# A change to a kernel

A Trainium2 kernel in raw Bass for eight cores. Each change is traced through the code before it is run; then its result is given, and at the end why.

## The inputs

From the reference program:

~~~python
D_MODEL = 1024
BATCH = 16
SEQ = 2048
DEPTH = 1
MOBA_HEADS = 8
MOBA_HEAD_DIM = 64
MOBA_BLOCK = 256
MOBA_TOPK = 3
MOBA_Q_CHUNK = 16
MOBA_WIDTH = MOBA_HEADS * MOBA_HEAD_DIM
DIFF_HEADS = 4
DIFF_HEAD_DIM = 64
DIFF_Q_BLOCK = 128
DIFF_WIDTH = DIFF_HEADS * 2 * DIFF_HEAD_DIM
N_BRANCHES = 2
IN_COLS = 3 * MOBA_WIDTH + 3 * DIFF_WIDTH + N_BRANCHES * D_MODEL
D_FF = -(-8 * D_MODEL // (3 * 256)) * 256
NORM_EPS = 1e-6
SUBLN_EPS = 1e-5
ALIBI_MAX_BIAS = 8.0
NEG = -1e30
def setup_inputs(seed: int = 0) -> dict:
    key = jax.random.key(seed)
    ks = jax.random.split(key, 17)
    L, D = DEPTH, D_MODEL
    def normal(k, shape, scale):
        return jax.random.normal(k, shape, dtype=jnp.float32) * scale
    def gain(k, n):
        return 1.0 + normal(k, (L, n), 0.05)
    return {
        'x': normal(ks[0], (BATCH, SEQ, D), 1.0),
        'norm_mix_pre_g': gain(ks[1], D),
        'w_in': normal(ks[2], (L, D, IN_COLS), D ** -0.5),
        'w_branch_a': normal(ks[3], (L, MOBA_WIDTH, D), MOBA_WIDTH ** -0.5),
        'w_branch_b': normal(ks[4], (L, DIFF_WIDTH, D), DIFF_WIDTH ** -0.5),
        'lam_q1': normal(ks[5], (L, DIFF_HEAD_DIM), 0.1),
        'lam_k1': normal(ks[6], (L, DIFF_HEAD_DIM), 0.1),
        'lam_q2': normal(ks[7], (L, DIFF_HEAD_DIM), 0.1),
        'lam_k2': normal(ks[8], (L, DIFF_HEAD_DIM), 0.1),
        'diff_subln_g': gain(ks[9], 2 * DIFF_HEAD_DIM),
        'w_out': normal(ks[10], (L, D, D), D ** -0.5),
        'norm_mix_post_g': gain(ks[11], D),
        'norm_ffn_pre_g': gain(ks[12], D),
        'w_gate': normal(ks[13], (L, D, D_FF), D ** -0.5),
        'w_up': normal(ks[14], (L, D, D_FF), D ** -0.5),
        'w_down': normal(ks[15], (L, D_FF, D), D_FF ** -0.5),
        'norm_ffn_post_g': gain(ks[16], D),
    }
~~~

## The kernel

This version passes the check below. Parts that the changes do not touch are left out, as marked.

~~~python
import numpy as np
import ml_dtypes
import concourse.bass as bass
import concourse.mybir as mybir
from concourse.bass_utils import run_bass_kernel_spmd
F32 = mybir.dt.float32
BF16 = mybir.dt.bfloat16
AF = mybir.ActivationFunctionType
ALU = mybir.AluOpType
AX = mybir.AxisListType
T = 2048
D = 1024
DFF = 2816
NF = DFF // 128
NFP = NF // 2
NEGM = -30000.0
NPB = 5
MBANK = ((0, 1, 5, 2), (3, 4, 6, 7))
LOWEST = -3.0e38
class Arena:
    def __init__(self, nc, base, top):
        self.nc = nc
        self.ptr = (base + 31) // 32 * 32
        self.top = top
        self.n = 0
    def alloc(self, name, shape, dtype):
        nbytes = 2 if dtype == BF16 else 4
        sz = nbytes
        for s in shape[1:]:
            sz *= s
        off = self.ptr
        self.ptr = (off + sz + 31) // 32 * 32
        assert self.ptr <= self.top, ("SBUF overflow", name, self.ptr, self.top)
        self.n += 1
        return self.nc.alloc_sbuf_tensor_at("%s_%d" % (name, self.n), list(shape), dtype, offset=off)
    def mark(self):
        return self.ptr
    def reset(self, m):
        self.ptr = m
def _alibi_slopes():
    n = 12
    slopes = 2.0 ** (-8.0 * np.arange(1, n + 1) / n)
    diff_idx = np.arange(4) * 3 + 2
    moba_idx = np.setdiff1d(np.arange(n), diff_idx)
    return slopes[moba_idx].astype(np.float32), slopes[diff_idx].astype(np.float32)
# ... lines 46 to 50 left out
    hi = (256 * (pos // 256)).astype(np.float32)
    lo = (pos % 256).astype(np.float32)
# ... lines 53 to 79 left out
def is_diff(g):
    return g % 2 == 0
def head_slot(g):
    return 4 + g // 2 if is_diff(g) else g // 2
class Unit:
    def __init__(self, g, mp, c, n, ch):
        self.g, self.mp, self.c, self.n, self.ch = g, mp, c, n, ch
        self.first, self.last = n == 0, n == c
        self.parts = [(0, 0, 256), (256, 128, 128)] if n == c else [(0, 0, 256), (256, 0, 256)]
        self.width = 384 if n == c else 512
def group_units(g):
    return [Unit(g, mp, c, n, 16 * g + 8 * mp + c) for mp in range(2) for c in range(8) for n in range(c + 1)]
UNITS = [u for g in range(8) for u in group_units(g)]
NU = len(UNITS)
CHUNK_END = [0] * 128
for _i, _u in enumerate(UNITS):
    CHUNK_END[_u.ch] = _i + 1
AHEAD = 2
PARTS = {"q": 4, "k": 4, "v": 8}
SINGLE = ("ks", "gi", "gm", "gr", "mt", "yt", "nt")
EMPTIED_BY_DVE = ("ks", "gi", "gm", "gr", "nt")
def is_pass(step):
    return step[0] in PARTS or step[0] in SINGLE
def pass_key(step):
    return step[:3] if step[0] in PARTS else step
def opens(step):
    return step[0] in SINGLE or (step[0] in PARTS and step[3] == 0)
def closes(step):
    return step[0] in SINGLE or (step[0] in PARTS and step[3] == PARTS[step[0]] - 1)
def proj(kind, g, c):
    return [(kind, g, c, p) for p in range(PARTS[kind])]
def guard(g, a, qts):
    return [("gr", g, a, qt, pc) for qt in qts for pc in range(qt // 4 + 1)]
def spread(steps, lo, hi):
    return [(lo + (hi - lo) * i / len(steps), st) for i, st in enumerate(steps)]
def early_steps():
    slots = [[] for _ in range(32)]
    passes = [proj(kind, 0, c) for c in range(4) for kind in "qk"] + [proj("v", 0, c) for c in range(4)]
    for i, steps in enumerate(passes):
        slots[i if i < 8 else 2 * i - 8] += steps
    for half, lo, hi in ((0, 5, 13), (1, 14, 30)):
        steps = guard(0, 0, range(8 * half, 8 * half + 8))
        for i, st in enumerate(steps):
            slots[lo + (hi - lo) * i // len(steps)].append(st)
        slots[hi].append(("nm", 0, 0, half))
        slots[hi + 1].append(("mt", 0, 0, half))
    return slots
EARLY_SLOTS = early_steps()
EARLY = [st for slot in EARLY_SLOTS for st in slot]
class Pass:
    def __init__(self, eng, bank, prev):
        self.eng, self.bank, self.prev, self.number = eng, bank, prev, 0
def columns(n):
    return 0.0035 + 0.000416 * n
class Schedule:
    SEM, TO_PSUM = 0.10, 0.27
    ACT_LEAD, DVE_LEAD, READY = 0.31, 1.14, 0.02
    PROJ_EARLY, OTHER_EARLY = 11.06, 29.0
    def __init__(self, first):
        self.first = first
        self.order, self.table, self.count = [], {}, {"act": 0, "dve": 0}
        self.pe, self.busy = 0.0, {"act": 0.0, "dve": 0.0, "pool": 0.0}
        self.done = {("nm", -1, 0, 0): 0.0}
        self.free, self.holder = {5: 0.0, 6: 0.0, 7: 0.0}, {5: None, 6: None, 7: None}
        self.later = []
        if not first:
            self.take_early()
    def register(self, step, bank):
        key = pass_key(step)
        eng = "dve" if step[0] in EMPTIED_BY_DVE else "act"
        self.table[key] = Pass(eng, bank, self.holder[bank])
        self.holder[bank] = key
    def number(self, step):
        n = self.table[pass_key(step)]
        self.count[n.eng] += 1
        n.number = self.count[n.eng]
    def take_early(self):
        bank = 7
        for step in EARLY:
            if is_pass(step):
                if opens(step):
                    bank = 13 - bank
                    self.register(step, bank)
                if closes(step):
                    self.number(step)
                    self.done[pass_key(step)] = 0.0
            else:
                self.done[step] = 0.0
        for half in range(2):
            self.done["rows", 0, 0, half] = 0.0
    def needs(self, step):
        kind = step[0]
        if kind == "qk":
            u = UNITS[step[1]]
            out = [("exp", step[1] - 3)] if step[1] >= 3 else []
            return out + ([("rows", u.g, u.mp, u.c // 4)] if u.n == 0 else [])
        if kind == "pv":
            u = UNITS[step[1]]
            out = [("exp", step[1]), ("v", u.g, u.n // 2)]
            return out + ([("fin", u.ch - 2)] if u.first and u.ch >= 2 else [])
        if kind in PARTS:
            _, g, c, part = step
            if part:
                return []
            out = [("qk" if kind != "v" else "pv", 72 * (g - 1) - 1)] if g >= 2 else []
            return out + [("nt", r) for r in range(4 * c, 4 * c + 4) if self.first] + [("wsl", g)]
        if kind == "ks":
            return [("hs", 7)] if self.first else []
        if kind == "gi":
            return [("ks", step[1]), ("q", step[1], step[3]), ("bias", step[1])]
        if kind == "gm":
            return [("gi",) + step[1:]]
# ... lines 192 to 210 left out
    def start(self, step):
        t = self.pe
        for key in self.needs(step):
            if key not in self.done:
                return None
            t = max(t, self.done[key])
        return max(t, min(self.free.values())) if opens(step) else t
    def after(self, eng, t, dur):
        self.busy[eng] = max(self.busy[eng], t) + dur
        return self.busy[eng] + self.SEM
    def bias_rows(self, g):
        done = self.done
        if 2 <= g < 8 and ("mt", g - 1, 0, 1) in done and ("qk", 72 * (g - 1) - 1) in done:
            done["bias", g] = max(done["mt", g - 1, 0, 1], done["qk", 72 * (g - 1) - 1]) + 4.5
    def place(self, step):
        self.order.append(step)
        done, kind, t = self.done, step[0], self.start(step)
# ... lines 228 to 256 left out
        else:
# ... lines 258 to 267 left out
            if closes(step):
                self.number(step)
                dur = {"q": 1.19, "k": 1.19, "v": 0.6, "mt": 0.27, "yt": 0.6, "gr": 0.155 + 0.00105 * width,
                       "ks": 0.3, "nt": 1.03}.get(kind, 0.69)
                end = self.after(n.eng, self.pe + self.TO_PSUM, dur)
                self.free[n.bank] = end
                done[pass_key(step)] = self.after(n.eng, 0.0, 0.55) if kind == "ks" else end
                if kind == "mt":
                    done[("rows",) + step[1:]] = end + 3.6
                    if step[2:] == (0, 1):
                        self.bias_rows(step[1] + 1)
                if kind == "nt":
                    done["read", step[1]] = self.pe
    def queues(self):
        done = self.done
        qs = {name: [] for name in ("nx", "nt", "hs", "proj", "gate", "gr", "yt", "qk", "pv")}
        for g in range(8):
            done["wsl", g] = 0.0
        if self.first:
            qs["nx"] = [(-99, ("nx", r)) for r in range(16)]
            qs["nt"] = [(-99, ("nt", r)) for r in range(16)]
            qs["hs"] = [(2 * n, ("hs", n)) for n in range(8)]
            done["wsl", 0], done["wsl", 1], done["bias", 0], done["bias", 1] = 16.0, 30.0, 28.0, 60.0
            qs["proj"] += [(-8, st) for c in range(4) for kind in "qkv" for st in proj(kind, 0, c)]
        else:
            done["wsl", 1], done["bias", 0], done["bias", 1] = 8.0, 0.0, 4.0
        for g in range(8):
            at = 72 * (g - 1)
            if g >= 1:
                qk = [st for c in range(4) for kind in "qk" for st in proj(kind, g, c)]
                qs["proj"] += spread(qk, at + 0.5, at + 29.85)
                qs["proj"] += spread([st for c in range(4) for st in proj("v", g, c)], at + 29.85, at + 66.71)
            if not is_diff(g):
                qs["gate"].append((at + 3.2, ("ks", g)))
                for a, lag in ((0, 37.3), (1, 41.8)):
                    for i, c in enumerate((2, 3)):
                        qs["gate"] += [(at + lag + 0.9 * i, ("gi", g, a, c)), (at + lag + 2.2 + 0.9 * i, ("gm", g, a, c))]
            for a in range(2):
                if g == 0 and a == 0 and not self.first:
                    continue
                begin = -60 if g == 0 and a == 0 else at + 36.0 if a == 0 else at + 72.1
                for half, lo, hi in ((0, 0.0, 11.0), (1, 11.0, 35.5)):
                    steps = guard(g, a, range(8 * half, 8 * half + 8))
                    qs["gr"] += spread(steps, begin + lo, begin + hi) if begin > -60 else [(-6, st) for st in steps]
                    qs["gr"] += [(begin + hi, ("nm", g, a, half)), (begin + hi + 1.6, ("mt", g, a, half))]
            lag = 6.3 if is_diff(g) else 3.3
            qs["yt"] += [(at + 72 + (36 + (b + 1) * (2 * b + 3) if b < 3 else 72) + lag, ("yt", g, b)) for b in range(4)]
        qs["gate"].sort(key=lambda p: p[0])
        qs["yt"].sort(key=lambda p: p[0])
        qs["yt"].pop()
        qs["qk"] = [(i - AHEAD, ("qk", i)) for i in range(NU)]
        qs["pv"] = [(i, ("pv", i)) for i in range(NU)]
        return qs
    def rank(self, name, step, late):
        if step[0] == "mt":
            return 100
        if name == "nt":
            return 90
        if name == "qk":
            return late + (50 if self.busy["act"] - self.pe < self.ACT_LEAD else 5)
        if name == "gr":
            return late + (35 if self.busy["dve"] - self.pe < self.DVE_LEAD else 3.2)
        return late + 40 if name == "pv" else late + 30 if name in ("gate", "yt") else 0.88 * late + 10
    def beside(self, qs, i):
# ... lines 332 to 334 left out
        if qs["nx"]:
            r = qs["nx"][0][1][1]
            waiting = qs["nt"] and ("hn", qs["nt"][0][1][1]) in self.done
            if (r < 2 or ("nt", r - 2) in self.table) and not (6 + 2.7 * r > self.pe + 3 and waiting):
                self.place(qs["nx"].pop(0)[1])
                moved = True
# ... lines 341 to 350 left out
        qs = self.queues()
# ... lines 352 to 385 left out
SCHEDULES = [Schedule(True).run(), Schedule(False).run()]
# ... lines 387 to 406 left out
def ffn_steps(early):
    return ffn_order(0, False) + ffn_order(1, early)
def row_loads(nseq):
    out = []
    for seq in range(nseq):
        out += [("o", seq, k) for k in range(16)]
        for half in range(2):
            if seq + 1 < nseq:
                out += [("n", seq + 1, 8 * half + k) for k in range(8)]
            out += [("f", seq, 8 * half + k) for k in range(8)]
    return out
def build(nseq=2):
    nc = bass.Bass("TRN2", target_bir_lowering=False)
    def din(name, shape, dt=F32):
        return nc.dram_tensor(name, list(shape), dt, kind="ExternalInput").ap()
# ... lines 422 to 440 left out
    y = nc.dram_tensor("y", [nseq, T, D], F32, kind="ExternalOutput").ap()
    x1s = nc.dram_tensor("x1s", [nseq, T, D], F32).ap()
    w_in_r = w_in.rearrange("(kc p) n -> p kc n", p=128)
    w_in_r4 = w_in.rearrange("(kc p) (a n) -> p kc a n", p=128, n=128)
# ... lines 445 to 451 left out
    ps = nc.alloc_psum_tensor("ps", [128, 8, 512], F32)
# ... lines 453 to 460 left out
    XIN = [ar.alloc("xin", [128, D], F32) for _ in range(3)]
    junk = ar.alloc("junk", [128, D], BF16)
    SSN, SSO, SSH, SSF = ([ar.alloc(nm, [128, 2], F32) for _ in range(4)] for nm in ("ssn", "sso", "ssh", "ssf"))
    TST = [ar.alloc("tst", [128, D], F32) for _ in range(2)]
    GB = ar.alloc("gain_ffn", [128, D], F32)
    norm_mark = ar.mark()
    HN = [ar.alloc("hn", [128, D], BF16) for _ in range(2)]
    GA = ar.alloc("gain_mix", [128, D], F32)
    norm_end = ar.mark()
    ar.reset(norm_mark)
    WSL = [ar.alloc("wsl", [128, 8, 384], BF16)]
# ... lines 472 to 478 left out
    REG = [ar.alloc("reg", [128, 8, T], BF16) for _ in range(2)]
# ... lines 480 to 484 left out
    WGU = [ar.alloc("wgu", [128, 8, 512], BF16) for _ in range(2)]
    sg_mark = ar.mark()
    SG = [ar.alloc("sg", [128, 512], F32) for _ in range(2)]
    ar.reset(wgu_mark)
    QK = [[ar.alloc("qk", [128, T], BF16) for _ in range(4)]]
    assert ar.mark() == sg_mark
    VV = [ar.alloc("vv", [128, 16, 130], BF16)]
# ... lines 492 to 494 left out
    PBF = [ar.alloc("pbf", [128, 512], BF16) for _ in range(NPB)]
# ... lines 496 to 499 left out
    YG = [ar.alloc("yg", [128, 16, 128], BF16) for _ in range(2)]
# ... lines 501 to 504 left out
    ind = [ar.alloc("ind", [65, 512], BF16) for _ in range(4)]
# ... lines 506 to 519 left out
    WM = [ar.alloc("wm", [128, 24, 128], BF16) for _ in range(2)]
    XFIRST = XIN + TST
# ... lines 522 to 526 left out
    HNF = [ar.alloc("hn_first", [128, D], BF16) for _ in range(2)]
    GAF = ar.alloc("gain_first", [128, D], F32)
    ar.reset(work)
    mT = ar.alloc("mT", [128, 8, T], BF16)
    SA = [ar.alloc("sa", [128, 512], F32) for _ in range(2)]
    SB_ = [ar.alloc("sb", [128, 512], F32) for _ in range(2)]
    assert ar.mark() <= merge_end
    TA = [TST[0][:, 512 * i:512 * i + 512] for i in range(2)]
    TB = [TST[1][:, 512 * i:512 * i + 512] for i in range(2)]
    FFN = [ffn_steps(seq + 1 < nseq) for seq in range(nseq)]
    PLAN = [SCHEDULES[min(seq, 1)] for seq in range(nseq)]
    BASE = [{"act": sum(p.count["act"] for p in PLAN[:seq]), "dve": sum(p.count["dve"] for p in PLAN[:seq])}
            for seq in range(nseq + 1)]
    LOADS = row_loads(nseq)
    LOAD = {what: i for i, what in enumerate(LOADS)}
    sem = nc.alloc_semaphore
# ... lines 543 to 555 left out
    s_hn = sem("normed_rows")
    s_tr = sem("transposed")
    s_trc = sem("transposes_copied")
    s_vv1 = sem("ones_beside_v")
    s_wsl = [sem("group_weights_%d" % i) for i in range(2)]
    s_qkx = [sem("bias_rows_%d" % i) for i in range(2)]
    s_pact = sem("passes_done_for_act")
    s_pdve = sem("passes_done_for_dve")
    s_eact = sem("passes_emptied_by_act")
    s_edve = sem("passes_emptied_by_dve")
# ... lines 566 to 569 left out
    s_qk = sem("scores")
# ... lines 571 to 604 left out
    def all_end(e):
        e.drain().then_inc(s_bar, 1)
        e.wait_ge(s_bar, 5)
    def rows_landed(what, seq, k):
        if what == "n" and seq == 0:
            return XFIRST[k], s_xf[k], 16
        i = LOAD[(what, seq, k)]
        return XIN[i % 3], s_x[i % 3], 16 * (i // 3 + 1)
    def rows_loaded(e, what, seq, k):
        rows, sem_, value = rows_landed(what, seq, k)
        e.wait_ge(sem_, value)
        return rows
    def rows_used(e, i):
        what, seq, k = LOADS[i]
        n = 16 * seq + k + 1
        if what == "n":
            e.wait_ge(s_hn, n)
        else:
            e.wait_ge(s_ot if what == "o" else s_pt, 3 * n)
    def stored(e, sems, seq, k):
        e.wait_ge(sems[k % 2], 16 * (8 * seq + k // 2 + 1))
    def pair(n):
        return 2 * (n % 3)
    def pair_reading(seq, n):
        if n < 16:
            return s_ot, 3 * (16 * seq + n) + 2
        half, r = divmod(n - 16, 52)
        if r < 44:
            return s_act, 44 * (2 * seq + half) + r + 1
        return s_pt, 3 * (16 * seq + 8 * half + r - 44) + 2
    def emptied(e, seq, key):
        e.wait_ge(*emptying(seq, key))
    def emptying(seq, key):
        n = PLAN[seq].table[key]
        return (s_eact if n.eng == "act" else s_edve), BASE[seq][n.eng] + n.number
    def made(e, seq, key):
        e.wait_ge(*making(seq, key))
    def making(seq, key):
        n = PLAN[seq].table[key]
        return (s_pact if n.eng == "act" else s_pdve), BASE[seq][n.eng] + n.number
    def down_read(e, seq, t):
        e.wait_ge(s_pt, 3 * (16 * (seq - 1) + t) + 2)
    def transposed(e, sems, seq, k):
        e.wait_ge(sems, 16 * (seq - 1) + k + 1)
    def accumulators(ch):
        return ps[:, 3 + ch % 2, :].rearrange("p (t d) -> p t d", t=2)
    def program_pe(e):
        def norm_transposes(seq, k, bank):
            psb = ps[:, bank, :].bitcast(BF16)
            hn = HNF if seq == 0 else HN
            for kc in range(8):
                ins = e.transpose(out=psb[:, kc * 128:(kc + 1) * 128], in_=hn[k % 2][:, kc * 128:(kc + 1) * 128],
                                  identity=ident[:])
                if kc == 0:
                    ins._wait_ge(s_hn, 16 * seq + k + 1)
            return ins
        def y_transposes(seq, g, b, bank):
            psb = ps[:, bank, :].bitcast(BF16)
            for t in range(4):
                ins = e.transpose(out=psb[:, t * 128:(t + 1) * 128], in_=YG[g % 2][:, 4 * b + t, :], identity=ident[:])
                if t == 0 and is_diff(g):
                    ins._wait_ge(s_dy, 32 * seq + 8 * (g // 2) + 2 * b + 2)
                elif t == 0:
                    ins._wait_ge(s_fin, 128 * seq + 16 * g + 8 + 2 * b + 2)
            return ins
        def out_transposes(seq, k):
            kk = 16 * seq + k
            psb = ps[:, 6 + k % 2, :].bitcast(BF16)
            if k >= 2:
                e.wait_ge(s_ftc, kk - 1)
            for kc in range(8):
                ins = e.transpose(out=psb[:, kc * 128:(kc + 1) * 128], in_=HN[k % 2][:, kc * 128:(kc + 1) * 128],
                                  identity=ident[:])
                if kc == 0:
                    ins._wait_ge(s_fhn, kk + 1)
            ins.then_inc(s_ftr, 1)
        def scores(seq, what):
# ... lines 682 to 689 left out
            for j, (col, q0, nq) in enumerate(u.parts):
# ... lines 691 to 695 left out
                if u.last:
                    ins = e.matmul(ps[:, sb, col:col + 128], lhsT=ident[:], rhs=negtri[:], start=False, stop=True)
            ins.then_inc(s_qk, 1)
        def weighted_sum(seq, what):
            u = UNITS[what]
            us = seq * NU + what
            chs = 128 * seq + u.ch
            pb = PBF[us % NPB]
            acc = accumulators(u.ch)
            v0, w = (0, 129) if is_diff(u.g) else ((0, 65), (65, 65))[u.mp]
            if u.mp == 0 and u.n == u.c and u.c % 2 == 0:
                emptied(e, seq, ("v", u.g, u.c // 2))
            if what == 0:
                e.wait_ge(s_vv1, 12 * seq + 5)
            if what == 72:
                e.wait_ge(s_vv1, 12 * seq + 12)
            if seq >= 1 and u.ch < 2 and u.first:
                down_read(e, seq, 14 + u.ch % 2)
            if u.first and chs >= 2:
                e.wait_ge(s_fin, chs - 1)
            begun = not u.first
            for j, (col, q0, nq) in enumerate(u.parts):
                for t in range(q0 // 128, 2):
                    pc = col + t * 128 - q0
                    ins = e.matmul(acc[:, t, 0:w], lhsT=pb[:, pc:pc + 128],
                                   rhs=VV[u.g % 2][:, 2 * u.n + j, v0:v0 + w], start=not begun,
                                   stop=u.last and j == t, skip_group_check=True)
# ... lines 723 to 726 left out
        def attention_pass(seq, step):
# ... lines 728 to 739 left out
            if kind in ("q", "k"):
                _, _, c, part = step
                if part == 0:
                    if g == 0 and seq == 0:
                        emptied(e, 0, ("nt", 4 * c + 3))
                    elif g == 0:
                        transposed(e, s_trc, seq, 4 * c + 3)
                    if kind == "q" and c == 0:
                        e.wait_ge(s_wsl[p], 48 * (4 * seq + g // 2 + 1))
                w0 = 0 if kind == "q" else 128
                for kc in (2 * part, 2 * part + 1):
                    ins = e.matmul(ps[:, bank, :], lhsT=w[:, kc, w0:w0 + 128], rhs=hT[:, kc, c * 512:(c + 1) * 512],
                                   start=(kc == 0), stop=(kc == 7))
                    if kc == 0 and free:
                        ins._wait_ge(*free)
            elif kind == "v":
                _, _, c, part = step
                i = part // 2
                tt = 4 * c + i
                for kc in range(4 * (part % 2), 4 * (part % 2) + 4):
                    ins = e.matmul(ps[:, bank, i * 128:(i + 1) * 128], lhsT=hT[:, kc, tt * 128:(tt + 1) * 128],
                                   rhs=w[:, kc, 256:384], start=(kc == 0), stop=(kc == 7))
                    if part == 0 and kc == 0 and free:
                        ins._wait_ge(*free)
            elif kind == "ks":
                e.wait_ge(s_wsl[p], 48 * (4 * seq + g // 2 + 1))
                e.wait_ge(s_hs, 10 * (seq + 1))
                for kc in range(8):
                    for h in range(2):
                        ins = e.matmul(ps[:, bank, 0:8], lhsT=w[:, kc, 128:256], rhs=hsx[:, h, kc, :],
                                       start=(kc == 0 and h == 0), stop=(kc == 7 and h == 1))
                        if kc == 0 and h == 0 and free:
                            ins._wait_ge(*free)
            elif kind == "gi":
                _, _, a, c = step
                if g == 1 and a == 0 and c == 2:
                    e.wait_ge(s_vv1, 12 * seq + 12)
                    e.wait_ge(s_ac, 32 * (seq + 1))
                if c == 2:
                    e.wait_ge(s_ks, 8 * seq + 2 * (g // 2) + a + 1)
                if a == 0 and c == 2:
                    e.wait_ge(s_qkx[p], 64 * (4 * seq + g // 2 + 1))
                if a == 0:
                    emptied(e, seq, ("q", g, c))
                ins = e.matmul(ps[0:72, bank, :], lhsT=diffw[a][:, :], rhs=QK[p][a][0:72, c * 512:(c + 1) * 512],
                               start=True, stop=True)
                if free:
                    ins._wait_ge(*free)
            elif kind == "gm":
                _, _, a, c = step
                if free:
                    e.wait_ge(*free)
                for hh in range(2):
                    cs = slice(hh * 256, (hh + 1) * 256)
# ... lines 794 to 797 left out
            elif kind == "gr":
# ... lines 799 to 813 left out
                if free:
                    ins._wait_ge(*free)
                if diagonal:
                    ins = e.matmul(ps[:, bank, k1 - 512 * pc - 128:k1 - 512 * pc], lhsT=negtri[:], rhs=ident[:],
                                   start=False, stop=True)
            elif kind == "yt":
                if free:
                    e.wait_ge(*free)
                ins = y_transposes(seq, g, step[2], bank)
            elif kind == "nt":
                if free:
                    e.wait_ge(*free)
                ins = norm_transposes(seq, step[1], bank)
            else:
                _, _, a, hf = step
                if free:
                    e.wait_ge(*free)
                if g == 0 and a == 0 and hf == 0:
                    e.wait_ge(s_vv1, 12 * seq + 5)
                ins = e.transpose(out=ps[0:80, bank, :].bitcast(BF16)[:, 0:128], in_=nmax[a][:, hf, :],
                                  identity=ident[:])
                ins._wait_ge(s_nm, 3 * (2 * (16 * seq + 2 * g + a) + hf + 1))
            if closes(step):
                ins.then_inc(s_pact if n.eng == "act" else s_pdve, 1)
        e.wait_ge(s_ident, 16)
        for seq in range(nseq):
            hT, yT = REG[seq % 2], REG[1 - seq % 2]
            for step in PLAN[seq].order:
# ... lines 842 to 845 left out
                elif is_pass(step):
                    attention_pass(seq, step)
            e.wait_ge(s_exp, NU * (seq + 1))
            e.wait_ge(s_eact, BASE[seq + 1]["act"])
            e.wait_ge(s_edve, BASE[seq + 1]["dve"])
            for step in range(33):
                if step < 32:
# ... lines 853 to 946 left out
    def row_scale(e, src, k, ring, s_done, s_source, value):
        ss = ring[k % 4]
        ins = e.activation(out=junk[:], in_=src, func=AF.Square, accum_out=ss[:, 0:1])
        ins._wait_ge(s_source, value)
        ins.then_inc(s_done, 1)
        ins = e.activation(out=ss[:, 1:2], in_=ss[:, 0:1], func=AF.Ln, scale=1.0 / D, bias=epsD[:, 0:1])
        ins._wait_ge(s_done, 3 * k + 1)
        ins.then_inc(s_done, 1)
        ins = e.activation(out=ss[:, 1:2], in_=ss[:, 1:2], func=AF.Exp, scale=-0.5)
        ins._wait_ge(s_done, 3 * k + 2)
        ins.then_inc(s_done, 1)
    def program_act(e):
        e.wait_ge(s_cset, 3)
        def norm_scale(seq, k):
            kk = 16 * seq + k
            if kk >= 4:
                e.wait_ge(s_hn, kk - 3)
            rows, s_rows, landed = rows_landed("n", seq, k)
            row_scale(e, rows[:], kk, SSN, s_rs, s_rows, landed)
        def norm_copy(seq, k, bank):
            ins = e.activation(out=REG[seq % 2][:, :, k * 128:(k + 1) * 128],
                               in_=ps[:, bank, :].bitcast(BF16).rearrange("p (k t) -> p k t", k=8), func=AF.Copy)
            ins._wait_ge(s_tr, 16 * (seq - 1) + k + 1)
            ins.then_inc(s_trc, 1)
        def y_copy(seq, g, b, bank):
            return e.activation(out=REG[1 - seq % 2][:, head_slot(g), b * 512:(b + 1) * 512],
                                in_=ps[:, bank, :].bitcast(BF16)[:, 0:512], func=AF.Copy)
        def out_rows_scale(seq, k):
            kk = 16 * seq + k
            row_scale(e, TST[k % 2][:], kk, SSH, s_frs, s_ot, 3 * kk + 3)
        def out_copy(seq, k):
            ins = e.activation(out=REG[seq % 2][:, :, k * 128:(k + 1) * 128],
                               in_=ps[:, 6 + k % 2, :].bitcast(BF16).rearrange("p (k t) -> p k t", k=8), func=AF.Copy)
            ins._wait_ge(s_ftr, 16 * seq + k + 1)
            ins.then_inc(s_ftc, 1)
# ... lines 982 to 1009 left out
        for seq in range(nseq):
            for step in PLAN[seq].order:
# ... lines 1012 to 1017 left out
                elif kind == "qk":
# ... lines 1019 to 1022 left out
                    ins = e.activation(out=PBF[us % NPB][:, 0:w], in_=ps[:, us % 3, 0:w], func=AF.Exp)
                    ins._wait_ge(s_qk, us + 1)
                    ins.then_inc(s_exp, 1)
                elif kind == "fb":
# ... lines 1027 to 1031 left out
                    for t in range(2):
                        ins = e.activation(out=dSQ[:, t, :], in_=dY[:, 2 * c + t, :], func=AF.Square,
                                           accum_out=dSS[f % 2][:, t:t + 1])
                        if t == 0:
                            ins._wait_ge(s_fin, 128 * seq + ch + 1)
                        ins.then_inc(s_dq, 1)
                    ins = e.activation(out=dRS[f % 4][:], in_=dSS[f % 2][:], func=AF.Ln, scale=1.0 / 128,
# ... lines 1039 to 1096 left out
    def rows_out(e, src_banks, ss, gain, resid, k, s_done, s_scaled):
        tst = TST[k % 2]
        for hf in range(2):
            ins = e.scalar_tensor_tensor(out=tst[:, hf * 512:(hf + 1) * 512], in0=ps[:, src_banks + hf, :],
                                         scalar=ss[:, 1:2], in1=gain[:, hf * 512:(hf + 1) * 512],
                                         op0=ALU.mult, op1=ALU.mult)
            if hf == 0:
                ins._wait_ge(s_scaled, 3 * k + 3)
            ins.then_inc(s_done, 1)
        ins = e.tensor_tensor(out=tst[:], in0=tst[:], in1=resid, op=ALU.add)
        ins._wait_ge(s_done, 3 * k + 2)
        ins.then_inc(s_done, 1)
    def program_dve(e):
# ... lines 1110 to 1112 left out
        def first_constants():
            for sl in range(2):
                e.memset(pmax[sl][:], LOWEST).then_inc(s_vv1, 1)
                e.memset(nmax[sl][:], 0.0).then_inc(s_vv1, 1)
            e.memset(VV[0][:, :, 0:130:129], 1.0).then_inc(s_vv1, 1)
        def second_constants():
            e.memset(VV[1][:, :, 0:130:129], 1.0).then_inc(s_vv1, 1)
            for sl in range(2):
                e.memset(diffw[sl][:], 0.0).then_inc(s_vv1, 1)
            for i in range(4):
                e.memset(ind[i][64:65, :], 1.0).then_inc(s_vv1, 1)
        def norm_rows(seq, k):
            kk = 16 * seq + k
            if seq == 0:
                x_k, gain, hn = XFIRST[k], GAF, HNF[k % 2]
            else:
                x_k, gain, hn = XIN[LOAD[("n", seq, k)] % 3], GA, HN[k % 2]
            if k == 0:
                e.wait_ge(s_ga, 16 * (2 * seq + 1))
            if k >= 2 and seq == 0:
                made(e, 0, ("nt", k - 2))
            elif k >= 2:
                transposed(e, s_tr, seq, k - 2)
            elif seq > 0:
                e.wait_ge(s_ftr, 16 * seq - 1 + k)
            ins = e.scalar_tensor_tensor(out=hn[:], in0=x_k[:], scalar=SSN[kk % 4][:, 1:2], in1=gain[:],
                                         op0=ALU.mult, op1=ALU.mult)
            ins._wait_ge(s_rs, 3 * kk + 3)
            ins.then_inc(s_hn, 1)
# ... lines 1142 to 1154 left out
        def out_rows_norm(seq, k):
            kk = 16 * seq + k
            if k == 0:
                e.wait_ge(s_gb, 16 * (2 * seq + 1))
            if k >= 2:
                e.wait_ge(s_ftr, kk - 1)
            ins = e.scalar_tensor_tensor(out=HN[k % 2][:], in0=TST[k % 2][:], scalar=SSH[kk % 4][:, 1:2], in1=GB[:],
                                         op0=ALU.mult, op1=ALU.mult)
            ins._wait_ge(s_frs, 3 * kk + 3)
            ins.then_inc(s_fhn, 1)
        def negated_maxima(seq, step):
            _, g, a, b = step
            m = 2 * (16 * seq + 2 * g + a) + b
            rm = rmax[a][:, 8 * b:8 * b + 8]
            ins = e.tensor_reduce(out=rm, in_=pmax[a][:, 8 * b:8 * b + 8, :], axis=AX.X, op=ALU.max)
            ins._wait_ge(*emptying(seq, ("gr", g, a, 8 * b + 7, 2 * b + 1)))
            ins.then_inc(s_nm, 1)
            ins = e.tensor_scalar(out=nmax[a][:, b, 0:8], in0=rm, scalar1=-1.0, scalar2=None, op0=ALU.mult)
            ins._wait_ge(s_nm, 3 * m + 1)
            ins.then_inc(s_nm, 1)
            ins = e.scalar_tensor_tensor(out=nmax[a][:, b, 8:16], in0=rm, scalar=-1.0, in1=nmax[a][:, b, 0:8],
                                         op0=ALU.mult, op1=ALU.subtract)
            ins._wait_ge(s_nm, 3 * m + 2)
            ins.then_inc(s_nm, 1)
        def empty_pass(seq, step):
# ... lines 1180 to 1211 left out
            else:
# ... lines 1213 to 1217 left out
                ins.then_inc(s_edve, 1)
        def finish_chunk(seq, ch):
            g, mp, c = ch // 16, (ch % 16) // 8, ch % 8
            chs = 128 * seq + ch
# ... lines 1222 to 1226 left out
            ins = e.reciprocal(out=r[:], in_=acc[:, :, lc])
            ins._wait_ge(s_pv, seq * NU + CHUNK_END[ch])
            ins.then_inc(s_rl, 1)
            if not is_diff(g):
# ... lines 1231 to 1242 left out
            else:
# ... lines 1244 to 1253 left out
                ins._wait_ge(s_dl, f + 1)
                e.scalar_tensor_tensor(out=dY[:, 2 * c + 1, :], in0=acc[:, 1, 1:129],
                                       scalar=rlam[c % 2][:, 1:2], in1=dY[:, 2 * c + 1, :],
                                       op0=ALU.mult, op1=ALU.add).then_inc(s_fin, 1)
        first_constants()
        for seq in range(nseq):
            second_constants()
            e.wait_ge(s_vv1, 12 * (seq + 1))
            for step in PLAN[seq].order:
                kind = step[0]
                if kind == "nx":
# ... lines 1265 to 1311 left out
            for entry in FFN[seq]:
# ... lines 1313 to 1319 left out
                elif kind == "es":
                    e.wait_ge(s_gu, 176 * (seq + 1))
                    e.wait_ge(s_act, 88 * (seq + 1))
                    e.wait_ge(s_hn, 16 * (seq + 2))
                    first_constants()
                    e.wait_ge(s_vv1, 12 * (seq + 1) + 5)
                elif kind == "early" and what[0] == "nm":
                    negated_maxima(seq + 1, what)
                elif kind == "early" and is_pass(what):
# ... lines 1329 to 1353 left out
                e.wait_ge(s_dn, 16 * (seq + 1))
        all_end(e)
    def program_pool(e):
        def group_weights(g):
            a0 = 12 + g // 2 if is_diff(g) else g // 2
            for i3 in range(3):
                e.dma_start(out=WSL[g % 2][:, :, i3 * 128:(i3 + 1) * 128],
                            in_=w_in_r4[:, :, a0 + 4 * i3, :]).then_inc(s_wsl[g % 2], 16)
        def next_weights(seq, g):
            made(e, seq, ("v", g - 2, 3))
            if not is_diff(g):
                made(e, seq, ("ks", g - 2))
            group_weights(g)
        def merge_weights(j):
            wm, js = WM[j % 2], 128 * j
            e.dma_start(out=wm[:, 0:4, :], in_=w_a_r[:, :, js:js + 128]).then_inc(s_wm[j % 2], 16)
            e.dma_start(out=wm[:, 4:8, :], in_=w_b_r[:, :, js:js + 128]).then_inc(s_wm[j % 2], 16)
            e.dma_start(out=wm[:, 8:16, :], in_=w_in_r[:, :, 3072 + js:3072 + js + 128]).then_inc(s_wm[j % 2], 16)
            e.dma_start(out=wm[:, 16:24, :], in_=w_in_r[:, :, 4096 + js:4096 + js + 128]).then_inc(s_wm[j % 2], 16)
        def gate_up_weights(fp):
            w = WGU[fp % 2]
            e.dma_start(out=w[:, :, 0:256], in_=w_gate_r[:, :, 256 * fp:256 * fp + 256]).then_inc(s_wgu[fp % 2], 16)
            e.dma_start(out=w[:, :, 256:512], in_=w_up_r[:, :, 256 * fp:256 * fp + 256]).then_inc(s_wgu[fp % 2], 16)
        def diff_outputs(seq, g):
            if g >= 2:
                made(e, seq, ("yt", g - 2, 3))
            for c in range(8):
                f = 32 * seq + 8 * (g // 2) + c
                ins = e.tensor_tensor(out=dYG[c % 2][:], in0=dY[:, 2 * c:2 * c + 2, :],
                                      in1=gsub[:].unsqueeze(1).to_broadcast([128, 2, 128]), op=ALU.mult)
                ins._wait_ge(s_fin, 128 * seq + 16 * g + 8 + c + 1)
                ins.then_inc(s_dg, 1)
                e.wait_ge(s_dg, f + 1)
                ins = e.tensor_tensor(out=YG[g % 2][:, 2 * c:2 * c + 2, :], in0=dYG[c % 2][:],
                                      in1=dRS[f % 4][:].unsqueeze(2).to_broadcast([128, 2, 128]), op=ALU.mult)
                ins._wait_ge(s_drs, 2 * f + 2)
                ins.then_inc(s_dy, 1)
        group_weights(0)
        e.wait_ge(s_hn, 8)
        for seq in range(nseq):
            e.wait_ge(s_dn, 16 * seq)
            group_weights(1)
            next_weights(seq, 2)
            e.wait_ge(s_ac, 32 * (seq + 1))
            diff_outputs(seq, 0)
# ... lines 1399 to 1409 left out
            diff_outputs(seq, 6)
            e.wait_ge(s_pv, seq * NU + 504)
            gate_up_weights(0)
            gate_up_weights(1)
# ... lines 1414 to 1426 left out
            if seq + 1 < nseq:
                e.wait_ge(s_hn, 16 * (seq + 2))
                e.wait_ge(s_tr, 16 * (seq + 1))
                group_weights(0)
        all_end(e)
    def program_sp(e):
        def bias_rows(seq, g):
            hA, hB = (8 + g // 2, 8 + g // 2) if is_diff(g) else (g - 1, g)
            q = QK[g % 2]
            if g >= 2:
                e.wait_ge(s_qk, seq * NU + 72 * (g - 1))
            for i, src in enumerate((c_qx[hA], c_qx[hB])):
                e.dma_start(out=q[i][64:80, :], in_=src).then_inc(s_qkx[g % 2], 16)
            for i, src in enumerate((c_kx[hA], c_kx[hB])):
                e.dma_start(out=q[2 + i][64:82, :], in_=src).then_inc(s_qkx[g % 2], 16)
        def max_rows(seq, g, a, hf):
            emptied(e, seq, ("mt", g, a, hf))
            for r in range(2):
                e.dma_start(out=QK[g % 2][a][80 + r:81 + r, hf * 1024:(hf + 1) * 1024].rearrange("o (t p) -> o t p", p=128),
                            in_=mrow[a][hf][8 * r:8 * r + 8, :]).then_inc(s_md[g % 2][a][hf], 16)
        def first_rows(k):
            e.dma_start(out=XFIRST[k][:], in_=x[0, k * 128:(k + 1) * 128, :]).then_inc(s_xf[k], 16)
        def load_rows(what, seq, k):
            i = LOAD[(what, seq, k)]
            if i >= 3:
                rows_used(e, i - 3)
            else:
                e.wait_ge(s_hn, 16)
            if what == "f":
                stored(e, s_os, seq, k)
            src = x1s if what == "f" else x
            e.dma_start(out=XIN[i % 3][:], in_=src[seq, k * 128:(k + 1) * 128, :]).then_inc(s_x[i % 3], 16)
        first_rows(0)
        e.dma_start(out=GAF[:], in_=g_pre.partition_broadcast(128)).then_inc(s_ga, 16)
        e.dma_start(out=ident[:], in_=c_ident).then_inc(s_ident, 16)
        for k in range(1, 6):
            first_rows(k)
        e.dma_start(out=negtri[:], in_=c_negtri).then_inc(s_negtri, 16)
        bias_rows(0, 0)
        for k in range(6, 16):
            first_rows(k)
        e.dma_start(out=lamt[:], in_=lamv.partition_broadcast(128)).then_inc(s_lamt, 16)
        for seq in range(nseq):
# ... lines 1470 to 1531 left out
def GU_USE(seq, half, fp):
    per = (6, 5)[fp % 2]
    return per * (2 * seq + half) + fp // 2 + 1
# ... lines 1535 to 1558 left out
~~~

## The check

Each version is built for the chip and then run in the instruction-level simulator with its race detector on. The run must end, and the outputs must be finite and agree with the reference within bounds. A version can fail by a data race, a semaphore race, a deadlock, NaN or inf, wrong values, a read of memory that it has not written, or a refusal by the build. The simulator fills memory that was never written with NaN and refuses most reads of bytes that still belong to an earlier tile.

## Change 1, to the kernel above

~~~diff
--- before.py
+++ after.py
@@ -133,10 +133,13 @@
     return 0.0035 + 0.000416 * n
 class Schedule:
     SEM, TO_PSUM = 0.10, 0.27
-    ACT_LEAD, DVE_LEAD, READY = 0.31, 1.14, 0.02
-    PROJ_EARLY, OTHER_EARLY = 11.06, 29.0
+    PLACES = {True: (0.317, 1.56, 0.012, 23.136, 39.177, -0.179, 30.398, 63.033, 36.0, 71.935, 6.738, 31.512, 36.597, 40.001),
+              False: (0.273, 1.341, 0.009, 26.821, 41.385, 3.672, 38.37, 56.447, 42.332, 66.575, 6.894, 22.702, 39.679, 12.361)}
     def __init__(self, first):
         self.first = first
+        (self.ACT_LEAD, self.DVE_LEAD, self.READY, self.PROJ_EARLY, self.OTHER_EARLY, self.QK_FROM, self.QK_TO, self.V_TO,
+         guard_a, guard_b, self.GUARD_HALF, self.GUARD_SPAN, mask_a, mask_b) = self.PLACES[first]
+        self.GUARD_FROM, self.MASK_LAG = (guard_a, guard_b), (mask_a, mask_b)
         self.order, self.table, self.count = [], {}, {"act": 0, "dve": 0}
         self.pe, self.busy = 0.0, {"act": 0.0, "dve": 0.0, "pool": 0.0}
         self.done = {("nm", -1, 0, 0): 0.0}
@@ -144,6 +147,9 @@
         self.later = []
         if not first:
             self.take_early()
+            self.busy["act"], self.busy["dve"], self.free[5] = 2.0, 5.1, 3.5
+            done = self.done
+            done["acc", 0], done["acc", 1] = 0.0, 3.5
     def register(self, step, bank):
         key = pass_key(step)
         eng = "dve" if step[0] in EMPTIED_BY_DVE else "act"
@@ -176,6 +182,8 @@
         if kind == "pv":
             u = UNITS[step[1]]
             out = [("exp", step[1]), ("v", u.g, u.n // 2)]
+            if u.first and u.ch < 2 and not self.first:
+                out.append(("acc", u.ch))
             return out + ([("fin", u.ch - 2)] if u.first and u.ch >= 2 else [])
         if kind in PARTS:
             _, g, c, part = step
@@ -273,7 +281,7 @@
                 self.free[n.bank] = end
                 done[pass_key(step)] = self.after(n.eng, 0.0, 0.55) if kind == "ks" else end
                 if kind == "mt":
-                    done[("rows",) + step[1:]] = end + 3.6
+                    done[("rows",) + step[1:]] = end + 3.9
                     if step[2:] == (0, 1):
                         self.bias_rows(step[1] + 1)
                 if kind == "nt":
@@ -287,7 +295,7 @@
             qs["nx"] = [(-99, ("nx", r)) for r in range(16)]
             qs["nt"] = [(-99, ("nt", r)) for r in range(16)]
             qs["hs"] = [(2 * n, ("hs", n)) for n in range(8)]
-            done["wsl", 0], done["wsl", 1], done["bias", 0], done["bias", 1] = 16.0, 30.0, 28.0, 60.0
+            done["wsl", 0], done["wsl", 1], done["bias", 0], done["bias", 1] = 22.0, 60.0, 24.0, 60.0
             qs["proj"] += [(-8, st) for c in range(4) for kind in "qkv" for st in proj(kind, 0, c)]
         else:
             done["wsl", 1], done["bias", 0], done["bias", 1] = 8.0, 0.0, 4.0
@@ -295,18 +303,18 @@
             at = 72 * (g - 1)
             if g >= 1:
                 qk = [st for c in range(4) for kind in "qk" for st in proj(kind, g, c)]
-                qs["proj"] += spread(qk, at + 0.5, at + 29.85)
-                qs["proj"] += spread([st for c in range(4) for st in proj("v", g, c)], at + 29.85, at + 66.71)
+                qs["proj"] += spread(qk, at + self.QK_FROM, at + self.QK_TO)
+                qs["proj"] += spread([st for c in range(4) for st in proj("v", g, c)], at + self.QK_TO, at + self.V_TO)
             if not is_diff(g):
                 qs["gate"].append((at + 3.2, ("ks", g)))
-                for a, lag in ((0, 37.3), (1, 41.8)):
+                for a, lag in enumerate(self.MASK_LAG):
                     for i, c in enumerate((2, 3)):
                         qs["gate"] += [(at + lag + 0.9 * i, ("gi", g, a, c)), (at + lag + 2.2 + 0.9 * i, ("gm", g, a, c))]
             for a in range(2):
                 if g == 0 and a == 0 and not self.first:
                     continue
-                begin = -60 if g == 0 and a == 0 else at + 36.0 if a == 0 else at + 72.1
-                for half, lo, hi in ((0, 0.0, 11.0), (1, 11.0, 35.5)):
+                begin = -60 if g == 0 and a == 0 else at + self.GUARD_FROM[a]
+                for half, lo, hi in ((0, 0.0, self.GUARD_HALF), (1, self.GUARD_HALF, self.GUARD_SPAN)):
                     steps = guard(g, a, range(8 * half, 8 * half + 8))
                     qs["gr"] += spread(steps, begin + lo, begin + hi) if begin > -60 else [(-6, st) for st in steps]
                     qs["gr"] += [(begin + hi, ("nm", g, a, half)), (begin + hi + 1.6, ("mt", g, a, half))]
@@ -556,7 +564,9 @@
     s_hn = sem("normed_rows")
     s_tr = sem("transposed")
     s_trc = sem("transposes_copied")
+    s_ind = sem("indicator_ones")
     s_vv1 = sem("ones_beside_v")
+    s_wf = [sem("first_weights_%d" % i) for i in range(3)]
     s_wsl = [sem("group_weights_%d" % i) for i in range(2)]
     s_qkx = [sem("bias_rows_%d" % i) for i in range(2)]
     s_pact = sem("passes_done_for_act")
@@ -646,6 +656,8 @@
         e.wait_ge(s_pt, 3 * (16 * (seq - 1) + t) + 2)
     def transposed(e, sems, seq, k):
         e.wait_ge(sems, 16 * (seq - 1) + k + 1)
+    def weights_landed(e, seq, g):
+        e.wait_ge(s_wsl[g % 2], 48 * (4 * seq + g // 2 + g % 2))
     def accumulators(ch):
         return ps[:, 3 + ch % 2, :].rearrange("p (t d) -> p t d", t=2)
     def program_pe(e):
@@ -706,9 +718,9 @@
             if u.mp == 0 and u.n == u.c and u.c % 2 == 0:
                 emptied(e, seq, ("v", u.g, u.c // 2))
             if what == 0:
-                e.wait_ge(s_vv1, 12 * seq + 5)
+                e.wait_ge(s_vv1, 8 * seq + 5)
             if what == 72:
-                e.wait_ge(s_vv1, 12 * seq + 12)
+                e.wait_ge(s_vv1, 8 * seq + 8)
             if seq >= 1 and u.ch < 2 and u.first:
                 down_read(e, seq, 14 + u.ch % 2)
             if u.first and chs >= 2:
@@ -744,8 +756,10 @@
                         emptied(e, 0, ("nt", 4 * c + 3))
                     elif g == 0:
                         transposed(e, s_trc, seq, 4 * c + 3)
-                    if kind == "q" and c == 0:
-                        e.wait_ge(s_wsl[p], 48 * (4 * seq + g // 2 + 1))
+                    if c == 0 and seq == 0 and g == 0:
+                        e.wait_ge(s_wf["qk".index(kind)], 16)
+                    elif kind == "q" and c == 0:
+                        weights_landed(e, seq, g)
                 w0 = 0 if kind == "q" else 128
                 for kc in (2 * part, 2 * part + 1):
                     ins = e.matmul(ps[:, bank, :], lhsT=w[:, kc, w0:w0 + 128], rhs=hT[:, kc, c * 512:(c + 1) * 512],
@@ -754,6 +768,8 @@
                         ins._wait_ge(*free)
             elif kind == "v":
                 _, _, c, part = step
+                if c == 0 and part == 0 and seq == 0 and g == 0:
+                    e.wait_ge(s_wf[2], 16)
                 i = part // 2
                 tt = 4 * c + i
                 for kc in range(4 * (part % 2), 4 * (part % 2) + 4):
@@ -762,7 +778,7 @@
                     if part == 0 and kc == 0 and free:
                         ins._wait_ge(*free)
             elif kind == "ks":
-                e.wait_ge(s_wsl[p], 48 * (4 * seq + g // 2 + 1))
+                weights_landed(e, seq, g)
                 e.wait_ge(s_hs, 10 * (seq + 1))
                 for kc in range(8):
                     for h in range(2):
@@ -772,15 +788,14 @@
                             ins._wait_ge(*free)
             elif kind == "gi":
                 _, _, a, c = step
-                if g == 1 and a == 0 and c == 2:
-                    e.wait_ge(s_vv1, 12 * seq + 12)
+                if g == 1 and c == 2:
+                    e.wait_ge(s_vv1, 8 * seq + 8)
+                    e.wait_ge(s_ind, 4 * (seq + 1))
                     e.wait_ge(s_ac, 32 * (seq + 1))
                 if c == 2:
                     e.wait_ge(s_ks, 8 * seq + 2 * (g // 2) + a + 1)
-                if a == 0 and c == 2:
                     e.wait_ge(s_qkx[p], 64 * (4 * seq + g // 2 + 1))
-                if a == 0:
-                    emptied(e, seq, ("q", g, c))
+                emptied(e, seq, ("q", g, c))
                 ins = e.matmul(ps[0:72, bank, :], lhsT=diffw[a][:, :], rhs=QK[p][a][0:72, c * 512:(c + 1) * 512],
                                start=True, stop=True)
                 if free:
@@ -829,7 +844,7 @@
                 if free:
                     e.wait_ge(*free)
                 if g == 0 and a == 0 and hf == 0:
-                    e.wait_ge(s_vv1, 12 * seq + 5)
+                    e.wait_ge(s_vv1, 8 * seq + 5)
                 ins = e.transpose(out=ps[0:80, bank, :].bitcast(BF16)[:, 0:128], in_=nmax[a][:, hf, :],
                                   identity=ident[:])
                 ins._wait_ge(s_nm, 3 * (2 * (16 * seq + 2 * g + a) + hf + 1))
@@ -1119,8 +1134,6 @@
             e.memset(VV[1][:, :, 0:130:129], 1.0).then_inc(s_vv1, 1)
             for sl in range(2):
                 e.memset(diffw[sl][:], 0.0).then_inc(s_vv1, 1)
-            for i in range(4):
-                e.memset(ind[i][64:65, :], 1.0).then_inc(s_vv1, 1)
         def norm_rows(seq, k):
             kk = 16 * seq + k
             if seq == 0:
@@ -1258,7 +1271,7 @@
         first_constants()
         for seq in range(nseq):
             second_constants()
-            e.wait_ge(s_vv1, 12 * (seq + 1))
+            e.wait_ge(s_vv1, 8 * (seq + 1))
             for step in PLAN[seq].order:
                 kind = step[0]
                 if kind == "nx":
@@ -1322,7 +1335,7 @@
                     e.wait_ge(s_act, 88 * (seq + 1))
                     e.wait_ge(s_hn, 16 * (seq + 2))
                     first_constants()
-                    e.wait_ge(s_vv1, 12 * (seq + 1) + 5)
+                    e.wait_ge(s_vv1, 8 * (seq + 1) + 5)
                 elif kind == "early" and what[0] == "nm":
                     negated_maxima(seq + 1, what)
                 elif kind == "early" and is_pass(what):
@@ -1354,16 +1367,17 @@
                 e.wait_ge(s_dn, 16 * (seq + 1))
         all_end(e)
     def program_pool(e):
-        def group_weights(g):
+        def group_weights(g, s_w):
             a0 = 12 + g // 2 if is_diff(g) else g // 2
             for i3 in range(3):
                 e.dma_start(out=WSL[g % 2][:, :, i3 * 128:(i3 + 1) * 128],
-                            in_=w_in_r4[:, :, a0 + 4 * i3, :]).then_inc(s_wsl[g % 2], 16)
+                            in_=w_in_r4[:, :, a0 + 4 * i3, :]).then_inc(s_w[i3], 16)
         def next_weights(seq, g):
             made(e, seq, ("v", g - 2, 3))
             if not is_diff(g):
                 made(e, seq, ("ks", g - 2))
-            group_weights(g)
+            e.wait_ge(s_qk, seq * NU + 72 * (g - 2) + 16)
+            group_weights(g, [s_wsl[g % 2]] * 3)
         def merge_weights(j):
             wm, js = WM[j % 2], 128 * j
             e.dma_start(out=wm[:, 0:4, :], in_=w_a_r[:, :, js:js + 128]).then_inc(s_wm[j % 2], 16)
@@ -1388,11 +1402,14 @@
                                       in1=dRS[f % 4][:].unsqueeze(2).to_broadcast([128, 2, 128]), op=ALU.mult)
                 ins._wait_ge(s_drs, 2 * f + 2)
                 ins.then_inc(s_dy, 1)
-        group_weights(0)
+        group_weights(0, s_wf)
         e.wait_ge(s_hn, 8)
         for seq in range(nseq):
             e.wait_ge(s_dn, 16 * seq)
-            group_weights(1)
+            group_weights(1, [s_wsl[1]] * 3)
+            for i in range(4):
+                e.memset(ind[i][64:65, :], 1.0).then_inc(s_ind, 1)
+            e.wait_ge(s_ind, 4 * (seq + 1))
             next_weights(seq, 2)
             e.wait_ge(s_ac, 32 * (seq + 1))
             diff_outputs(seq, 0)
@@ -1427,7 +1444,7 @@
             if seq + 1 < nseq:
                 e.wait_ge(s_hn, 16 * (seq + 2))
                 e.wait_ge(s_tr, 16 * (seq + 1))
-                group_weights(0)
+                group_weights(0, [s_wsl[0]] * 3)
         all_end(e)
     def program_sp(e):
         def bias_rows(seq, g):
@@ -1459,11 +1476,13 @@
         first_rows(0)
         e.dma_start(out=GAF[:], in_=g_pre.partition_broadcast(128)).then_inc(s_ga, 16)
         e.dma_start(out=ident[:], in_=c_ident).then_inc(s_ident, 16)
-        for k in range(1, 6):
+        for k in range(1, 5):
             first_rows(k)
         e.dma_start(out=negtri[:], in_=c_negtri).then_inc(s_negtri, 16)
         bias_rows(0, 0)
-        for k in range(6, 16):
+        for k in range(5, 16):
+            if k in (5, 7, 9):
+                e.wait_ge(s_wf[(k - 5) // 2], 16)
             first_rows(k)
         e.dma_start(out=lamt[:], in_=lamv.partition_broadcast(128)).then_inc(s_lamt, 16)
         for seq in range(nseq):
~~~

### Trace

1. The diff, hunk by hunk.
- `PLACES` replaces the class constants: 14 numbers per schedule for leads, projection spread, guard starts and mask lags.
- `__init__` for the second schedule: start values for `busy`, `free[5]`, `done["acc", 0/1]`.
- `needs("pv")`: an `("acc", ch)` key for ch 0 and 1.
- Rows delay 3.6 to 3.9; first `wsl` and `bias` times.
- `queues`: spreads taken from the table, mask lags per a.
- New semaphores `s_ind` and `s_wf[3]`; helper `weights_landed`.
- PE: `s_vv1` counts from 12 to 8 per sequence; first q, k, v wait on `s_wf`; `gi` waits widened.
- DVE: the four `ind` memsets are removed.
- Pool: `group_weights` takes its semaphores, `next_weights` gains an `s_qk` wait, and Pool writes `ind[i][64:65, :]`.
- SP: row loads 5, 7 and 9 wait on `s_wf`.

2. Does the tuple unpack? The targets are 8 attributes (ACT_LEAD to V_TO), `guard_a, guard_b`, GUARD_HALF, GUARD_SPAN, `mask_a, mask_b`: 14. The True tuple has 14 values, ending 36.597 and 40.001; the False tuple has 14, ending 39.679 and 12.361. `queues` reads the same names. Closed.

3. Is `("acc", ch)` ever missing, stalling the scheduler? It is asked only when `not self.first`, and `done["acc", 0], done["acc", 1]` are set in `__init__` for that case, before `run`. Bank 5 is a key of `free`. Closed.

4. `s_vv1` by hand. `first_constants` makes 2+2+1 = 5. `second_constants` now makes 1+2 = 3. Seq 0: 5, then 8; DVE waits `8 * (seq + 1)` = 8. At `es` in seq 0 it reaches 13, and the wait is `8 * (seq + 1) + 5` = 13. Seq 1 ends at 16, and the wait is 16. PE: unit 0 waits 5 or 13, unit 72 waits 8 or 16, `mt` waits 5 or 13, `gi` waits 8 or 16. All are reachable and mean the same writes as before, less the four `ind` memsets. Every printed use is converted.

5. `s_wsl[0]` by hand. Group 0 of seq 0 now goes to `s_wf`. Then g=2 gives 48, g=4 96, g=6 144, seq 1 g=0 192, g=2 240. `weights_landed` is `48 * (4 * seq + g // 2 + g % 2)`: g=2 48, g=4 96, g=6 144, seq 1 g=0 192, g=2 240. They agree.
`s_wsl[1]`: g=1 48, g=3 96, g=5 144, g=7 192, seq 1 g=1 240. The formula gives 48 for g=1 (0+0+1), 96 for g=3, and 240 for seq 1 g=1. They agree.
Could increments of two groups mix under one wait? g=4 is issued only after `made(e, seq, ("v", g - 2, 3))`, a pass which follows the g=2 wait on PE. The three DMAs of one group share a semaphore but are waited for at the full sum. The Trainium skill's DMA page says only the full count means that the data landed, and that is what is used.

6. The first weights. DMA i3 increments `s_wf[i3]` by 16. Column slices 0:128, 128:256 and 256:384 are q, k and v: `w0 = 0` for q, 128 for k, and `256:384` for v. `"qk".index(kind)` is 0 for q and 1 for k. The v wait stands at c=0, part 0. So each slice is waited for before its first matmul on in-order PE. Later c use the same slices. In seq 1, k and v follow q, which waits 192. The refill of `WSL[0]` for g=2 waits for v (0,3), after all three waits. Closed.

7. Can SP now hang? `(k - 5) // 2` gives 0, 1, 2 for k = 5, 7, 9. These increments come from `group_weights(0, s_wf)`, Pool's first instructions, with nothing before them. Pool's next wait, `s_hn` 8, needs rows 0 to 7, which SP issues after `s_wf[0]` and `s_wf[1]`. There is no cycle.

8. Does the added `s_qk` wait in `next_weights` close a cycle? For g=2 it is `seq * NU + 16`. PE's q(2) is placed only after `("qk", 72 * (g - 1) - 1)`, that is 71. For g=3: wait 88, q(3) after 143. For g=7: wait 376, q(7) after 431. The wait is always behind an earlier PE instruction than the weight wait. Could Pool be held from something that PE needs before unit 16? The `ind` memsets stand before `next_weights(seq, 2)`, and `diff_outputs(0)` starts from chunk 8, unit 36 and later. Pool's middle order is left out; the printed head gives no cycle.

9. The moved memset. Is it legal? GpSimd writes SBUF, one partition starting at 64, bf16; no PSUM. Who reads row 64? The mask products in `gm`, whose lines are partly left out. PE waits `s_ind` 4*(seq+1) at `g == 1 and c == 2`, for either a, before any `gm`, since `gm` needs its `gi`. Counts: 4 in seq 0, 8 in seq 1. Pool's own wait reaches the same value.
Could the later time in seq 0 hit first-phase rows? DVE formerly wrote these bytes at the start, unordered with SP's row loads, and they had to survive until group 1; an overlap with `XFIRST` would have broken that. Seq 1: Pool stands behind `s_dn` 16, all down products of seq 0. Those follow the activations, which follow the merge. DVE formerly held the same `s_dn` wait. The remaining DVE row output touches PSUM, `TST`, `GB` and `XIN`, which lie before `norm_mark`. No printed overlap is unordered.

10. The second schedule reverses the masks: a=1 at lag 12.361, a=0 at 39.679. In the old code only a=0 waited for bias rows and q, so this order could read unwritten rows of `QK[p][1]`. Now `s_qkx` is waited whenever c == 2, and `emptied(e, seq, ("q", g, c))` for each a. The `s_ks` wait of `+ a + 1` is higher for a=1, and `ks` comes first at 3.2, so both values arrive from one earlier pass. `gi` and `gm` banks use keyed `emptying` numbers computed from the new order. The DVE side of `gi` and `gm` is partly left out; whether its counts assume a=0 first cannot be seen.

11. Are the order-counted maxima kept? `s_nm` counts 2*(16*seq+2g+a)+half. `qs["gr"]` is never sorted, and is built by g, a, half. Starts of 42.332 (span 22.702, ending 65.0) and 66.575 leave it in that order, as do 36.0 and 71.935 in the first schedule. The first `mt` at 66.634 passes 66.575 by a little, but the list order rules. Correct.

12. Do earlier projections overwrite live `QK` or `VV`? `needs` keeps q and k behind the last scores of g-2, and v behind its last weighted sum. A change of spread alone cannot move them past that. Unit order and the accumulator waits `down_read` and `s_fin` are unchanged.

13. Weighing. No printed line gives a wrong count, a cycle or an unordered access. The riskiest new access is the early a=1 `gi` read of `QK[p][1]`, closed by the widened `s_qkx` and `emptied` waits; next is Pool's `ind` write, closed by `s_dn` before and `s_ind` after. The remaining risk lies in left-out counts that may assume a=0 first. The forecast is a pass.

Verdict before the run: it passes the check (chance of passing: 79 in 100).

### Result

The version passed the check. It also gave the right result on a Trainium2 chip.

## Why change 1 passed

A near version failed with a data race:

~~~text
RaceCondition: Single-core race (core 0)
READ(ind_80_122) without proper synchronization with prior op WRITE(ind_80_122) which is Pool instruction #194, but this READ is only synchronized with Pool instructions through #106.
Prior Instruction I-1072 :  PL Memset out=[dt.bfloat16@ind_80_122_set+32768:[[512, 1], [1, 512]]] mode=Const constant=16256  update:S[indicator_ones]++1
[cut]
~~~

From that version to this one:

~~~diff
--- before.py
+++ after.py
@@ -789,5 +789,5 @@
             elif kind == "gi":
                 _, _, a, c = step
-                if g == 1 and a == 0 and c == 2:
+                if g == 1 and c == 2:
                     e.wait_ge(s_vv1, 8 * seq + 8)
                     e.wait_ge(s_ind, 4 * (seq + 1))
@@ -795,8 +795,6 @@
                 if c == 2:
                     e.wait_ge(s_ks, 8 * seq + 2 * (g // 2) + a + 1)
-                if a == 0 and c == 2:
                     e.wait_ge(s_qkx[p], 64 * (4 * seq + g // 2 + 1))
-                if a == 0:
-                    emptied(e, seq, ("q", g, c))
+                emptied(e, seq, ("q", g, c))
                 ins = e.matmul(ps[0:72, bank, :], lhsT=diffw[a][:, :], rhs=QK[p][a][0:72, c * 512:(c + 1) * 512],
                                start=True, stop=True)
~~~

The easiest place to break is the order of the two mask passes of group 1. `PLACES[False]` ends in `39.679, 12.361`, so the times in the `gate` queue put a=1 about 27 units before a=0 in the second sequence. The passing kernel had `((0, 37.3), (1, 41.8))` for both sequences: a=0 came first, so waiting only at a=0 covered a=1 as well. There DVE wrote the ones, under `s_vv1`.

Now Pool writes `ind[i][64:65, :]` and adds 4 to `s_ind` per sequence. The guard `if g == 1 and c == 2:` makes PE wait `4 * (seq + 1)` at whichever a comes first. PE is in order, so every later mask pass stands behind it.

The near version kept `a == 0` in that guard. In the second sequence its a=1 passes came before any `s_ind` wait of that sequence, and the message reports a read of `ind_80_122` synchronized only through Pool #106, while the write is Pool #194. That write updates `indicator_ones`; offset 32768 is 64 rows of 512, and 16256 is bf16 1.0. In the first sequence only six DMAs and a few waits precede the memsets, so #194 is likely the second sequence's. The message does not name the reader; likely it is a `gm` product. The repair also makes a=1 wait on `s_qkx` and on its q passes; the message shown does not report those reads. The rule comes from the code and the message: a wait must precede the first reader in issue order.

The trace in hindsight. The forecast was right. Step 10 decided it with the reversed lags, 12.361 for a=1 against 39.679 for a=0; step 9 closed the `ind` read, noting that PE waits `s_ind` "for either a". Recounting the 14 values and the `s_vv1`, `s_wsl` and `s_qk` counts finds no wrong total. Three statements are inexact, and none changes the verdict. In step 11 the `mt` at 66.634 is the second-half one of a=0, not the first, which stands at 50.826. In step 7 SP issues only rows 5 to 7 of rows 0 to 7 after the `s_wf` waits. Step 8 says "always" but checks only q: `ks` also waits for the weights, and in the second schedule `needs` puts it behind no score.

Step 13 put the `ind` write second; the near run shows that it was a real hazard. Step 10's doubt about DVE counts that assume a=0 first, and step 8's about Pool's left-out middle, rested on unseen lines. The pass settles both for the simulator, and the separate chip run gave the right result.

To carry over. When a schedule change reverses two passes, or a write moves to another engine, check that each wait placed at only one of the passes still stands before the first reader in the new order, in every sequence.
